# A change to a kernel

A Trainium2 kernel in raw Bass. Each change is traced through the code before it is run; then its result is given, and at the end why.

## The inputs

From the reference program:

~~~python
D_MODEL = 1024
BATCH = 1
SEQ = 512
DEPTH = 1
CHUNK = 64
Q_BLOCK = 128
ROPE_THETA = 10000.0
EPS = 1e-6
GN_EPS = 1e-5
NEG_BIG = -1e30
A_HEADS = 8
A_HEAD_DIM = 64
IDX_HEADS = 8
IDX_DIM = 64
TOPK_MAX = 256
A_WIDTH = A_HEADS * A_HEAD_DIM
R_HEADS = 4
R_QK_DIM = 128
R_V_DIM = 256
R_WIDTH = R_HEADS * R_V_DIM
D_FF = 2816
PLE_DIM = 256
IN_SPLITS = (
    A_HEADS * A_HEAD_DIM,
    A_HEAD_DIM,
    A_HEAD_DIM,
    IDX_HEADS * IDX_DIM,
    IDX_DIM,
    IDX_HEADS,
    R_HEADS * R_QK_DIM,
    R_HEADS * R_QK_DIM,
    R_HEADS * R_V_DIM,
    R_HEADS * R_V_DIM,
    D_MODEL,
    D_MODEL,
)
IN_WIDTH = sum(IN_SPLITS)
N_MIXERS = 4
NORM_EPS = 1e-6
GLA_HEADS = 4
GLA_DK = D_MODEL // 2
GLA_DV = D_MODEL
GLA_RANK = 16
GLA_TAU = 16.0
GLA_CHUNK = 64
GLA_IN = 2 * GLA_DK + 2 * GLA_DV + GLA_RANK
RWKV_HEAD = 64
RWKV_HEADS = D_MODEL // RWKV_HEAD
RWKV_DECAY_RANK = 64
RWKV_A_RANK = 64
RWKV_GATE_RANK = 128
RWKV_GN_EPS = 64e-5
RWKV_SHIFT_MIXES = 6
SB_HEADS = 16
def setup_inputs(seed=0):
    out = dict(first_inputs(seed))
    for name, value in second_inputs(seed + 1).items():
        if name != "x":
            out[name + "_2"] = value
    return out
def setup_inputs(seed=0):
    import zlib
    import numpy as np
    out = dict(_drawn_inputs(seed))
    spreads = {}
    factors = {'ffn1_norm': 3.48,
     'ret_gn': 4.979,
     'ffn2_norm': 3.613,
     'ple_norm': 31.231,
     'l0_gla_out_norm_2': 5.097,
     'l0_norm2_2': 4.155,
     'l0_ffn_conv_b_2': 4.284,
     'final_norm_2': 8.376}
    for name, (base, spread) in spreads.items():
        noise = np.random.default_rng([zlib.crc32(name.encode()), seed]).standard_normal(out[name].shape)
        drawn = base * np.exp(spread * noise) if base else spread * noise
        out[name] = jnp.asarray(drawn.astype(out[name].dtype))
    for name, factor in factors.items():
        out[name] = (out[name] * factor).astype(out[name].dtype)
    return out
~~~

## The kernel

This version passes the check below. Parts that the changes do not touch are left out, as marked.

~~~python
from contextlib import ExitStack
import numpy as np
import concourse.bass as bass
from concourse import mybir
F32 = mybir.dt.float32
F32R = mybir.dt.float32r
I32 = mybir.dt.int32
ALU = mybir.AluOpType
ACT = mybir.ActivationFunctionType
AX_X = mybir.AxisListType.X
P = 128
S = 512
NT = S // P
D = 1024
KD = D // P
FF = 2816
KF = FF // P
CHUNK = 64
TOPK = min(256, S // 4)
TOPK_STEPS = 8
A_HEADS, A_DIM = 8, 64
AVW = A_DIM + A_HEADS
R_HEADS, R_QK, R_V = 4, 128, 256
G_HEADS, G_DK, G_DV, G_RANK, G_TAU = 4, 128, 256, 16, 16.0
PLE = 256
NORM_EPS, GN_EPS = 1e-6, 1e-5
NEG_BIG = -1e30
SCORE_MAX = 3.0e38
TAKEN = -3.0e38
RING = 4
BANKS = 4
SLAB = 8 * P
DOWN_SLABS = 3
DOWN_LAST = (KF - 2 * 8) * P
TWO_PI = 2.0 * np.pi
PI_A = 6.28125
PI_B = float(np.float32(np.floor((TWO_PI - PI_A) * 2 ** 21) / 2 ** 21))
PI_C = float(np.float32(TWO_PI - PI_A - PI_B))
PI_MAX = 3.1415925
VECTORS = [("ffn1_norm", KD), ("mix_norm", KD), ("ret_gn", KD), ("ffn2_norm", KD), ("ple_norm", KD),
           ("final_norm", KD), ("l0_norm1", KD), ("gla_out_norm", KD), ("l0_norm2", KD), ("final_norm_2", KD),
           ("b_alpha", 4), ("conv_w0", 2 * KF), ("conv_w1", 2 * KF), ("conv_w2", 2 * KF), ("conv_b", 2 * KF)]
COL = {name: sum(n for _, n in VECTORS[:i]) for i, (name, _) in enumerate(VECTORS)}
NCOLS = sum(n for _, n in VECTORS)
C_ID, C_MASK, C_INV_A, C_INV_R, C_SGN_A, C_SGN_R, NCONST = 0, P, P + CHUNK, P + CHUNK + 1, P + CHUNK + 2, P + CHUNK + 3, P + CHUNK + 4
MIX = [("rg", 0, 0),
# ... lines 47 to 90 left out
PLE_STEPS = [("pgate", 0), ("pgate", 1), ("pproj", 0), ("pproj", 1)] + [("pgate", m) for m in range(2, KD)]
GLA = [("alow",), ("gv", 0), ("alpha",), ("gk", 0), ("cum",), ("gq", 0), ("gpre", 0), ("gv", 1), ("gsc", 0),
# ... lines 93 to 99 left out
PROJECTS = {"avw": (1, 1), "rv": (2, 2), "rg": (1, 1), "kk": (1, 1), "iq": (1, 1), "rq": (1, 1), "rk": (1, 1),
# ... lines 101 to 103 left out
GATES = ("rg", "ga", "gb", "pgate", "gr")
ROPE = ("kk", "iq", "aq", "rq", "rk")
class Plan:
    def __init__(self):
        self.slabs = self.tiles = self.mids = 0
        self.release = []
        self.width = []
        self.first = {}
    def up(self, name):
        self.first[name] = (self.slabs, self.tiles)
        for _ in range(2 * KF):
            self.tiles += 1
            self.release.append(("tile", self.tiles))
            self.width.append(SLAB)
        self.slabs += 2 * KF
    def down(self, name):
        self.first[name] = (self.slabs, self.tiles)
        for _ in range(KD):
            self.tiles += 1
            for s in range(DOWN_SLABS - 1):
                self.mids += 1
                self.release.append(("mid", self.mids))
                self.width.append(SLAB)
            self.release.append(("tile", self.tiles))
            self.width.append(DOWN_LAST)
        self.slabs += KD * DOWN_SLABS
    def steps(self, name, steps):
        self.first[name] = (self.slabs, self.tiles)
        for step in steps:
            slabs, tiles = PROJECTS.get(step[0], (0, 0))
            self.first[step] = (self.slabs, self.tiles)
            self.tiles += tiles
            for _ in range(slabs):
                self.release.append(("tile", self.tiles))
                self.width.append({"avw": KD * AVW, "alow": KD * G_RANK}.get(step[0], SLAB))
            self.slabs += slabs
def layer_program(nc, A, out):
    plan = Plan()
# ... lines 142 to 150 left out
    N = plan.slabs
    with ExitStack() as ctx:
        def sb(name, shape, dt=F32, on=ctx):
            return on.enter_context(nc.sbuf_tensor(name, shape, dt))
        def sem(name):
            return ctx.enter_context(nc.semaphore(name))
# ... lines 157 to 162 left out
        tmp = sb("tmp", [P, 6, S])
        side = sb("side", [P, 2, S])
        ssum = sb("ssum", [P, S])
        rstd = sb("rstd", [P, S])
        ones = sb("ones", [P, P])
        cols = sb("cols", [P, NCOLS])
        consts = sb("consts", [P, NCONST])
        eps = sb("eps", [P, 2])
        rstd_tok = sb("rstd_tok", [P, NT])
        small = sb("small", [P, 176])
        gate_t, up_t, sq = tmp[:, 0:2, :], tmp[:, 2:4, :], tmp[:, 4:6, :]
        gres, ssum2 = side[:, 0, :], side[:, 1, :]
        pt = sq
        cos_a, sin_a = side[:, 0, :], side[:, 1, :]
        neg_max, row_sum, row_max, row_inv = (small[:, c:c + 16] for c in (16, 32, 64, 80))
        v_mean = small[:, 56:64]
        top8 = small[:, 168:176]
        head_sq, head_root, head_x, head_rstd = (small[:, c:c + 16] for c in (96, 112, 128, 144))
        ident = consts[:, C_ID:C_ID + P]
        with ExitStack() as region:
            hid_hi = sb("hid_hi", [P, KF, S], F32R, region)
            hid_lo = sb("hid_lo", [P, KF, S], F32R, region)
        with ExitStack() as region:
            yr_hi = sb("yr_hi", [P, KD, S], F32R, region)
            yr_lo = sb("yr_lo", [P, KD, S], F32R, region)
# ... lines 188 to 191 left out
                bias = sb("bias", [P, NT * (NT + 1) // 2 * P], F32, inner)
# ... lines 193 to 230 left out
        acc = ctx.enter_context(nc.psum_tensor("acc", [P, BANKS, S], F32))
        aux = ctx.enter_context(nc.psum_tensor("aux", [P, 4, S], F32))
# ... lines 233 to 245 left out
        tile_freed = sem("tile_freed")
        u_hi_ready = sem("u_hi_ready")
        u_ready = sem("u_ready")
        sq_ready = sem("sq_ready")
        sq_added = sem("sq_added")
        stat_done = sem("stat_done")
        ms2_ready = sem("ms2_ready")
        root_ready = sem("root_ready")
        rstd_ready = sem("rstd_ready")
        dve_step = sem("dve_step")
# ... lines 256 to 284 left out
        ry_done = sem("ry_done")
        ry_sq = sem("ry_sq")
        ry_sum = sem("ry_sum")
        var_ready = sem("var_ready")
        ry_freed = sem("ry_freed")
        yr_ready = sem("yr_ready")
        split_in = sem("split_in")
        split_hi = sem("split_hi")
        split_ready = sem("split_ready")
        p_split = sem("p_split")
        h_updated = sem("h_updated")
        out_ready = sem("out_ready")
        al_ln = sem("al_ln")
        al_ready = sem("al_ready")
        gd_ready = sem("gd_ready")
        ge_ready = sem("ge_ready")
        gqk_ready = sem("gqk_ready")
        gke_done = sem("gke_done")
        gke_ready = sem("gke_ready")
        gs_done = sem("gs_done")
        gsc_ready = sem("gsc_ready")
        gkv_done = sem("gkv_done")
        gst_ready = sem("gst_ready")
        go_sq = sem("go_sq")
        gon_ready = sem("gon_ready")
        gt_done = sem("gt_done")
        branch_b = [gated_b[:, :], side[:, 0, :], side[:, 1, :], ssum[:, :]]
        SQ = [0, 8, 16, 24, 32, 48, 56, 64]
# ... lines 313 to 329 left out
        FFNS = 3
        def nth(steps, step):
            return steps.index(step)
        def gates_before(step):
            before = {"rg": 1, "ga": 1, "gb": 1, "pgate": 2, "gr": 2}[step[0]]
            return before * KF + nth(gate_steps, step)
# ... lines 336 to 339 left out
        TABLES = [(C_INV_A, 0.25, cos_a, None), (C_INV_A, 0.0, sin_a, C_SGN_A),
                  (C_INV_R, 0.25, up_t[:, 0, :], None), (C_INV_R, 0.0, up_t[:, 1, :], C_SGN_R)]
        GATES_FFN = [0, KF + nth(gate_steps, ("pgate", 0)), 2 * KF + len(gate_steps)]
# ... lines 343 to 345 left out
        def probs_of(b, hd):
            n = (b + 1) * P
            return probs[:, probs_at[b] + hd * n:probs_at[b] + (hd + 1) * n]
        def state_bank(c):
            at = (c // 2) % 2 * G_DV
            return aux[:, c // 4 * 2 + c % 2, at:at + G_DV]
        def blk(b):
            return slice(b * P, (b + 1) * P)
        def load_count(n):
            return 16 * (n // RING + 1)
        block = ctx.enter_context(nc.Block())
        @block.sync
        def _(sp):
            def load(n, src):
                if n >= RING:
                    sp.wait_ge(lo_ready, n - RING + 1)
                sp.dma_start(w_raw[:, n % RING, 0:plan.width[n]], src).then_inc(raw_loaded[n % RING], 16)
            def load_up(name, w, first=0):
                n0 = plan.first[name][0]
                with sp.Fori(first // RING, 2 * KF // RING) as i:
                    for j in range(RING):
                        sp.wait_ge(lo_ready, i * RING + (n0 + j - RING + 1))
                        sp.dma_start(w_raw[:, (n0 + j) % RING, :], w[i * RING + j]).then_inc(raw_loaded[(n0 + j) % RING], 16)
            def load_down(name, w):
                n0 = plan.first[name][0]
                with sp.Fori(0, 2) as i:
                    for j in range(4 * DOWN_SLABS):
                        width, at = plan.width[n0 + j], (j % DOWN_SLABS) * SLAB
                        sp.wait_ge(lo_ready, i * (4 * DOWN_SLABS) + (n0 + j - RING + 1))
                        sp.dma_start(w_raw[:, (n0 + j) % RING, 0:width],
                                     w[i * 4 + j // DOWN_SLABS][:, at:at + width]).then_inc(raw_loaded[(n0 + j) % RING], 16)
# ... lines 377 to 390 left out
            def load_mix(upto):
                while loaded[0] < min(upto, mix_end):
                    n = loaded[0]
                    load(n, A["w_avw"] if n == avw else A["w_mix"][n - mix0 - (n > avw)])
                    loaded[0] += 1
# ... lines 396 to 398 left out
            for step in MIX:
                n, t = plan.first[step]
                load_mix(n + 6)
                if step[0] in ROPE:
                    z = nth(rope_steps, step)
                    half = 64 if step[0] in ("rq", "rk") else 32
                    sp.wait_ge(tile_freed, t + 1)
                    for g in range(P // half):
                        to, of = g * half, (g ^ 1) * half
                        sp.dma_start(up_t[to:to + half, z % 2, :], gate_t[of:of + half, z % 2, :]).then_inc(swapped[z % 2], 16)
                if step == ("rot", "kk"):
                    sp.wait_ge(rope_ready, 1)
                    for rows in (slice(0, 64), slice(64, 128)):
                        sp.dma_start(ikd[rows, :], wts[0:64, 0:S]).then_inc(keys_copied, 16)
                        sp.dma_start(akd[rows, :], wts[64:128, 0:S]).then_inc(keys_copied, 16)
                if step[0] == "ry" and step[1] + 1 < R_HEADS:
                    sp.wait_ge(rw_ready, NT * (step[1] + 1))
                    sp.dma_start(dec[:, :], A["decay"][step[1] + 1]).then_inc(dec_loaded, 16)
            load_up("up2", A["w_up2"])
            load_down("down2", A["w_down2"])
            ple0 = plan.first["ple"][0]
            for n in range(ple0, ple0 + 4):
                load(n, A["w_ple"][n - ple0])
            sp.wait_ge(tile_done, plan.first["ple"][1])
            sp.dma_start(p_raw[:, :, :], A["pT"]).then_inc(ple_loaded, 16)
            for n in range(ple0 + 4, plan.first["gla"][0]):
                load(n, A["w_ple"][n - ple0])
            gla0 = plan.first["gla"][0]
            load(gla0, A["w_alow"])
            for n in range(gla0 + 1, gla0 + RING):
                load(n, A["w_gla"][n - gla0 - 1])
            sp.wait_ge(h_updated, KD)
            sp.dma_start(walpha[0:G_RANK, :], A["w_alpha"]).then_inc(ple_loaded, 16)
            for n in range(gla0 + RING, plan.first["up3"][0]):
                load(n, A["w_gla"][n - gla0 - 1])
            load_up("up3", A["w_up3"])
            load_down("down3", A["w_down3"])
            for c in range(KD):
                sp.wait_ge(out_ready, c + 1)
                sp.dma_start(out[c], h[:, c, :]).then_inc(out_stored, 16)
            sp.wait_ge(out_stored, 16 * KD)
        @block.gpsimd
        def _(pool):
            pool.memset(ones[:, :], 1.0).then_inc(consts_set, 1)
            pool.memset(eps[:, 0:1], NORM_EPS).then_inc(consts_set, 1)
            pool.memset(eps[:, 1:2], GN_EPS).then_inc(consts_set, 1)
            def lo_part(slot, width, count):
                pool.wait_ge(hi_ready, count)
                pool.tensor_tensor(w_lo[:, slot, 0:width], w_raw[:, slot, 0:width], w_hi[:, slot, 0:width].bitcast(F32),
                                   ALU.subtract).then_inc(lo_ready, 1)
            def lo_run(n0, n1):
                rounds = (n1 - n0) // RING
                if rounds:
                    with pool.Fori(0, rounds) as i:
                        for j in range(RING):
                            lo_part((n0 + j) % RING, SLAB, i * RING + (n0 + j + 1))
                for n in range(n0 + rounds * RING, n1):
                    lo_part(n % RING, SLAB, n + 1)
            def lo_down(n0):
                with pool.Fori(0, 2) as i:
                    for j in range(4 * DOWN_SLABS):
                        lo_part((n0 + j) % RING, plan.width[n0 + j], i * (4 * DOWN_SLABS) + (n0 + j + 1))
            def rotate(of):
# ... lines 462 to 465 left out
                x, y = gate_t[:, z % 2, :], up_t[:, z % 2, :]
                pool.wait_ge(tile_freed, plan.first[of][1] + 1)
                if kind in ("rq", "rk") and of[1]:
                    pool.wait_ge(rs_done, NT * of[1])
# ... lines 470 to 472 left out
                pool.wait_ge(swapped[z % 2], 16 * sum(2 if s[0] in ("rq", "rk") else 4 for s in rope_steps[z % 2:z + 1:2]))
                pool.tensor_tensor(y, y, sin, ALU.mult).then_inc(rotated, 1)
                pool.wait_ge(rotated, z + 1)
                pool.tensor_tensor(dst, dst, y, ALU.add).then_inc(rope_ready, 1)
            def at(name):
                return plan.first[name][0]
# ... lines 479 to 481 left out
            for step in MIX:
# ... lines 483 to 486 left out
                if step[0] == "rv":
                    for i in range(2):
                        pool.wait_ge(mean_ready, 2 * step[1] + i + 1)
                        part, mean = rv[:, step[1] % 2, 2 * i:2 * i + 2, :], v_mean[:, 4 * (step[1] % 2) + 2 * i:4 * (step[1] % 2) + 2 * i + 2]
                        pool.tensor_tensor(part, part, mean.unsqueeze(2).to_broadcast([P, 2, R_V]), ALU.add).then_inc(rv_ready, 1)
                if step[0] == "rlo":
                    for half in range(2):
                        pool.wait_ge(split_hi, nth(split_steps, (step, half)) + 1)
                        c = 2 * step[1] + half
                        pool.tensor_tensor(yr_lo[:, c, :], y_sq[:, half, :], yr_hi[:, c, :].bitcast(F32), ALU.subtract).then_inc(yr_ready, 1)
                if step[0] == "rot":
                    rotate(step[1:])
            lo_run(at("up2"), at("down2"))
            lo_down(at("down2"))
            lo_run(at("ple"), at("gla"))
            lo_part(at("gla") % RING, plan.width[at("gla")], at("gla") + 1)
            lo_run(at("gla") + 1, at("down3"))
            lo_down(at("down3"))
        @block.scalar
        def _(act):
            done = [0]
            def hi_part(slot, width, count, used):
                act.wait_ge(raw_loaded[slot], count)
                if used is not None:
                    act.wait_ge(used[0], used[1])
                act.activation(w_hi[:, slot, 0:width], w_raw[:, slot, 0:width], ACT.Copy).then_inc(hi_ready, 1)
            def split_slabs(upto):
                while done[0] < min(upto, N):
                    n = done[0]
                    used = None
                    if n >= RING:
                        kind, count = plan.release[n - RING]
                        used = (tile_done if kind == "tile" else slab_used, count)
                    hi_part(n % RING, plan.width[n], load_count(n), used)
                    done[0] += 1
            def norm_chunk(k, c, gain, tile=None):
                if tile is not None:
                    act.wait_ge(tile_freed, tile + 1)
                if gain is not None:
                    act.activation(u_hi[:, c, :], h[:, c, :], ACT.Copy, scale=gain).then_inc(u_hi_ready, 1)
                e = SQ[k] + c
                if e >= 2:
                    act.wait_ge(sq_added, e - 1)
                act.activation(sq[:, e % 2, :], h[:, c, :], ACT.Square).then_inc(sq_ready, 1)
            def root(k):
                act.wait_ge(stat_done, k + 1)
                act.activation(sq[:, 1, :], aux[:, 0, :], ACT.Sqrt, bias=eps[:, 0:1], scale=1.0 / D).then_inc(root_ready, 1)
            def ffn_up(f, name):
                n0, t0 = plan.first[name]
                def pair(b, i2, i4, split_a, split_b):
                    split_a()
                    act.wait_ge(tile_freed, i4 + (t0 + 2 * b + 1))
                    act.activation(gate_t[:, b, :], gate_t[:, b, :], ACT.Silu).then_inc(gate_act, 1)
                    act.wait_ge(prod_ready, i2 + (f * KF + b + 1))
                    act.activation(hid_hi[:, i2 + b, :], up_t[:, b, :], ACT.Copy).then_inc(prod_hi, 1)
                    split_b()
                rounds = KF // 2
                with act.Fori(0, rounds - 1) as i:
                    for b in range(2):
                        def ahead(j):
                            n = n0 + RING + j
                            hi_part(n % RING, SLAB, i * 16 + load_count(n), (tile_done, i * 4 + (t0 + j + 1)))
                        pair(b, i * 2, i * 4, lambda: ahead(2 * b), lambda: ahead(2 * b + 1))
                done[0] = n0 + 4 * rounds
                for b in range(2):
                    p = 2 * (rounds - 1) + b
                    pair(b, 2 * (rounds - 1), 4 * (rounds - 1), lambda: split_slabs(n0 + 2 * p + 5), lambda: split_slabs(n0 + 2 * p + 6))
            def conv_up(f, name):
                n0, t0 = plan.first[name]
                def conv_col(vector, i2, p, part):
                    return cols[:, bass.ds(i2 + (COL[vector] + part * KF + p), 1)]
                def last_tap(part, dst, i2, p):
                    act.wait_ge(tile_freed, i2 * 2 + (t0 + 2 * p + part + 1))
                    act.activation(dst, (z_gate, z_up)[part][:, 2:2 + S], ACT.Identity, scale=conv_col("conv_w2", i2, p, part),
                                   bias=conv_col("conv_b", i2, p, part)).then_inc(conv_tap, 1)
                def hidden_hi(i2, p):
                    act.wait_ge(prod_ready, i2 + (f * KF + p + 1))
                    act.activation(hid_hi[:, i2 + p, :], conv_v, ACT.Copy).then_inc(prod_hi, 1)
                def gate(i2, p):
                    act.wait_ge(conv_done, i2 * 2 + (2 * p + 1))
                    act.activation(y_gate[p % 2], y_gate[p % 2], ACT.Silu).then_inc(gate_act, 1)
                def pair(i2, p, split_a, split_b, first=False):
                    last_tap(0, y_gate[p % 2], i2, p)
                    split_a()
                    if not first:
                        hidden_hi(i2, p - 1)
                    last_tap(1, y_up, i2, p)
                    split_b()
                    gate(i2, p)
                pair(0, 0, lambda: split_slabs(n0 + RING + 1), lambda: split_slabs(n0 + RING + 2), True)
                rounds = KF // 2 - 1
                with act.Fori(0, rounds) as i:
                    for p in (1, 2):
                        def ahead(j):
                            n = n0 + RING + j
                            hi_part(n % RING, SLAB, i * 16 + load_count(n), (tile_done, i * 4 + (t0 + j + 1)))
                        pair(i * 2, p, lambda: ahead(2 * p), lambda: ahead(2 * p + 1))
                done[0] = n0 + RING + 2 * (2 * rounds + 1)
                pair(0, KF - 1, lambda: split_slabs(n0 + RING + 2 * KF - 1), lambda: split_slabs(n0 + RING + 2 * KF))
                hidden_hi(0, KF - 1)
            def ffn_down(name, k, gain):
                n0, t0 = plan.first[name]
                for m in range(KD):
                    if m < KD - 1:
                        split_slabs(n0 + DOWN_SLABS * (m + 1) + RING)
                    norm_chunk(k, m, gain(m), t0 + m)
                    if m == KD - 1:
                        split_slabs(n0 + DOWN_SLABS * (m + 1) + RING)
                    if name == "down1" and 1 <= m <= len(TABLES):
                        table(m - 1)
            def table(i):
                dst, scale = TABLES[i][2:]
                act.wait_ge(angle_ready, i + 1)
                act.activation(dst, gate_t[:, 1, :], ACT.Sin, scale=1.0 if scale is None else consts[:, scale:scale + 1]).then_inc(table_ready, 1)
            def split_to_hi(step, half, dst, src):
                act.wait_ge(split_in, nth(made_steps, (step, half)) + 1)
                act.activation(dst, src, ACT.Copy).then_inc(split_hi, 1)
            def col(name, c):
                return cols[:, COL[name] + c:COL[name] + c + 1]
            split_slabs(1)
            act.wait_ge(vec_loaded, 16)
            for c in range(KD):
                act.wait_ge(x_loaded[c], 16)
                act.activation(u_hi[:, c, :], h[:, c, :], ACT.Copy, scale=col("ffn1_norm", c)).then_inc(u_hi_ready, 1)
            split_slabs(2)
            for c in range(KD):
# ... lines 613 to 620 left out
            ffn_down("down1", 1, lambda m: col("mix_norm", m))
            act.wait_ge(stat_done, 2)
            act.activation(small[:, 0:NT], aux[:, 1, 0:NT], ACT.Sqrt, bias=eps[:, 0:1], scale=1.0 / D)
            act.activation(sq[:, 1, :], aux[:, 0, :], ACT.Sqrt, bias=eps[:, 0:1], scale=1.0 / D).then_inc(root_ready, 1)
# ... lines 625 to 683 left out
            def gla_squares(m):
                act.wait_ge(h_updated, m + 1)
                for e, scale in ((0, 1.0), (1, col("final_norm", m))):
                    act.wait_ge(sq_added, SQ[4] + 2 * m + e - 1)
                    act.activation(sq[:, e, :], h[:, m, :], ACT.Square, scale=scale).then_inc(sq_ready, 1)
            def gla_hi(c):
                act.wait_ge(h_updated, c + 1)
                act.activation(u_hi[:, c, :], h[:, c, :], ACT.Copy, scale=small[:, 48 + c:49 + c]).then_inc(u_hi_ready, 1)
# ... lines 692 to 715 left out
            for step in GLA:
# ... lines 717 to 730 left out
                elif kind == "gpre":
# ... lines 732 to 735 left out
                    act.activation(gate_t[:, 0, :], gcum[:, r, :], ACT.Exp, scale=1.0 / G_TAU).then_inc(ge_ready, 1)
                    act.activation(gate_t[:, 1, :], gcum[:, r, :], ACT.Exp, scale=-1.0 / G_TAU).then_inc(ge_ready, 1)
                    act.wait_ge(gd_ready, r + 1)
                    act.activation(up_t[:, 0, :], up_t[:, 0, :], ACT.Exp, scale=1.0 / G_TAU).then_inc(ge_ready, 1)
                elif kind == "gsc":
                    r = step[1]
                    act.wait_ge(gke_done, r + 1)
                    if r:
                        act.wait_ge(gkv_done, 7 * r)
                    act.activation(gket[:, :, :], aux[:, 3, :].rearrange("p (a b) -> p a b", a=NT), ACT.Copy).then_inc(gke_ready, 1)
                elif kind == "gout":
                    r = step[1]
# ... lines 748 to 754 left out
                    act.activation(head_root[:, NT * r:NT * (r + 1)], head_sq[:, NT * r:NT * (r + 1)], ACT.Sqrt,
                                   bias=eps[:, 0:1], scale=1.0 / G_DV).then_inc(root_ready, 1)
                elif kind == "gr":
                    act.wait_ge(tile_freed, t + 1)
                    act.activation(gkq[:, step[1] % 2, :], gkq[:, step[1] % 2, :], ACT.Silu).then_inc(gate_act, 1)
                elif kind == "gt":
                    split_to_hi(step, 0, gy_hi[:, step[1], :], up_t[:, step[1] % 2, :])
                elif kind == "gwout":
                    norm_chunk(5, step[1], col("l0_norm2", step[1]), t)
                split_slabs(n + PROJECTS.get(kind, (0, 0))[0] + RING)
            root(9)
            conv_up(2, "up3")
            ffn_down("down3", 6, lambda m: None)
            root(10)
        @block.vector
        def _(dve):
            step_no = [0]
            def link(ins):
                step_no[0] += 1
                ins.then_inc(dve_step, 1)
                dve.wait_ge(dve_step, step_no[0])
            def col(name, c):
                return cols[:, COL[name] + c:COL[name] + c + 1]
            def norm_chunk(k, c, gain):
                if gain is not None:
                    u_lo_chunk(k, c, gain)
                e = SQ[k] + c
                dve.wait_ge(sq_ready, e + 1)
                add_squares(ssum, e, c == 0)
            def u_lo_chunk(k, c, gain):
                dve.wait_ge(u_hi_ready, KD * k + c + 1)
                dve.scalar_tensor_tensor(u_lo[:, c, :], h[:, c, :], gain, u_hi[:, c, :].bitcast(F32),
                                         ALU.mult, ALU.subtract).then_inc(u_ready, 1)
            def add_squares(total, e, first):
                if first:
                    dve.tensor_copy(total[:, :], sq[:, e % 2, :]).then_inc(sq_added, 1)
                else:
                    dve.wait_ge(sq_added, e)
                    dve.tensor_tensor(total[:, :], total[:, :], sq[:, e % 2, :], ALU.add).then_inc(sq_added, 1)
            def inverse_root(dst, ms, scale, epsilon, x, root):
                link(dve.tensor_scalar(x, ms, scale, epsilon, ALU.mult, ALU.add))
                return newton(dst, x, root)
            def newton(dst, x, root):
                link(dve.reciprocal(root, root))
                link(dve.tensor_tensor(x, x, root, ALU.mult))
                link(dve.tensor_tensor(x, x, root, ALU.mult))
                link(dve.tensor_scalar(x, x, -0.5, 1.5, ALU.mult, ALU.add))
                return dve.tensor_tensor(dst, x, root, ALU.mult)
            def rstd_of_norm(roots, count):
                dve.wait_ge(root_ready, roots)
                inverse_root(rstd[:, :], aux[:, 0, :], 1.0 / D, NORM_EPS, sq[:, 0, :], sq[:, 1, :]).then_inc(rstd_ready, 1)
                dve.wait_ge(rstd_ready, count)
            def ffn_up(f, name):
                t0 = plan.first[name][1]
                with dve.Fori(0, KF // 2) as i:
                    for b in range(2):
                        dve.wait_ge(tile_done, i * 4 + (t0 + 2 * b + 1))
                        dve.tensor_tensor(gate_t[:, b, :], acc[:, (t0 + 2 * b) % BANKS, :], rstd[:, :], ALU.mult).then_inc(tile_freed, 1)
                        dve.wait_ge(tile_done, i * 4 + (t0 + 2 * b + 2))
                        dve.tensor_tensor(up_t[:, b, :], acc[:, (t0 + 2 * b + 1) % BANKS, :], rstd[:, :], ALU.mult).then_inc(tile_freed, 1)
                        dve.wait_ge(gate_act, i * 2 + (GATES_FFN[f] + b + 1))
                        dve.wait_ge(tile_freed, i * 4 + (t0 + 2 * b + 2))
                        dve.tensor_tensor(up_t[:, b, :], gate_t[:, b, :], up_t[:, b, :], ALU.mult).then_inc(prod_ready, 1)
                        dve.wait_ge(prod_hi, i * 2 + (f * KF + b + 1))
                        dve.tensor_tensor(hid_lo[:, i * 2 + b, :], up_t[:, b, :], hid_hi[:, i * 2 + b, :].bitcast(F32),
                                          ALU.subtract).then_inc(hid_ready, 1)
            def conv_up(f, name):
                t0 = plan.first[name][1]
                dve.memset(z_gate[:, 0:2], 0.0)
                dve.memset(z_up[:, 0:2], 0.0)
                def conv_col(vector, i2, p, part):
                    return cols[:, bass.ds(i2 + (COL[vector] + part * KF + p), 1)]
                def evict(part, i2, p):
                    c = 2 * p + part
                    dve.wait_ge(tile_done, i2 * 2 + (t0 + c + 1))
                    if p:
                        dve.wait_ge(conv_done, i2 * 2 + (c - 1))
                    dve.tensor_tensor((z_gate, z_up)[part][:, 2:2 + S], acc[:, (t0 + c) % BANKS, :], rstd[:, :], ALU.mult).then_inc(tile_freed, 1)
                def taps(part, y, i2, p):
                    z, c = (z_gate, z_up)[part], 2 * p + part
                    dve.wait_ge(conv_tap, i2 * 2 + (c + 1))
                    dve.scalar_tensor_tensor(y, z[:, 1:1 + S], conv_col("conv_w1", i2, p, part), y, ALU.mult, ALU.add).then_inc(conv_step, 1)
                    dve.wait_ge(conv_step, i2 * 2 + (c + 1))
                    dve.scalar_tensor_tensor(y, z[:, 0:S], conv_col("conv_w0", i2, p, part), y, ALU.mult, ALU.add).then_inc(conv_done, 1)
                def product(i2, p):
                    dve.wait_ge(gate_act, i2 + (GATES_FFN[f] + p + 1))
                    dve.wait_ge(conv_done, i2 * 2 + (2 * p + 2))
                    if p:
                        dve.wait_ge(hid_ready, i2 + (2 * KF + 2 + p))
                    dve.tensor_tensor(conv_v, y_gate[p % 2], y_up, ALU.mult).then_inc(prod_ready, 1)
                def hidden_lo(i2, p):
                    dve.wait_ge(prod_hi, i2 + (f * KF + p + 1))
                    dve.tensor_tensor(hid_lo[:, i2 + p, :], conv_v, hid_hi[:, i2 + p, :].bitcast(F32), ALU.subtract).then_inc(hid_ready, 1)
                def pair(i2, p):
                    evict(0, i2, p)
                    taps(1, y_up, i2, p - 1)
                    product(i2, p - 1)
                    evict(1, i2, p)
                    taps(0, y_gate[p % 2], i2, p)
                    hidden_lo(i2, p - 1)
                evict(0, 0, 0)
                evict(1, 0, 0)
                taps(0, y_gate[0], 0, 0)
                with dve.Fori(0, KF // 2 - 1) as i:
                    for p in (1, 2):
                        pair(i * 2, p)
                pair(0, KF - 1)
                taps(1, y_up, 0, KF - 1)
                product(0, KF - 1)
                hidden_lo(0, KF - 1)
            def table(i):
                inv, quarter = TABLES[i][:2]
                angle, turns = gate_t[:, 1, :], rstd[:, :]
                if i == 0:
                    dve.wait_ge(pos_loaded, 16)
                    dve.wait_ge(consts_loaded, 16)
                else:
                    dve.wait_ge(table_ready, i)
                link(dve.tensor_scalar(angle, gate_t[:, 0, :].bitcast(I32), consts[:, inv:inv + 1], None, ALU.mult))
                link(dve.tensor_scalar(turns.bitcast(I32), angle, 1.0 / TWO_PI, quarter, ALU.mult, ALU.add))
                link(dve.tensor_copy(turns, turns.bitcast(I32)))
                for part in (PI_A, PI_B, PI_C):
                    link(dve.scalar_tensor_tensor(angle, turns, -part, angle, ALU.mult, ALU.add))
                link(dve.tensor_scalar(angle, angle, quarter * TWO_PI, PI_MAX, ALU.add, ALU.min))
                dve.tensor_scalar(angle, angle, -PI_MAX, None, ALU.max).then_inc(angle_ready, 1)
            def ffn_down(name, k, gain, half):
                t0 = plan.first[name][1]
                for m in range(KD):
                    dve.wait_ge(tile_done, t0 + m + 1)
                    dve.scalar_tensor_tensor(h[:, m, :], acc[:, (t0 + m) % BANKS, :], half, h[:, m, :],
                                             ALU.mult, ALU.add).then_inc(tile_freed, 1)
                    norm_chunk(k, m, gain(m))
                    if name == "down1" and m < len(TABLES):
                        table(m)
            def lo_part(step, half, dst, src, hi):
                dve.wait_ge(split_hi, nth(split_steps, (step, half)) + 1)
                dve.tensor_tensor(dst, src, hi.bitcast(F32), ALU.subtract).then_inc(split_ready, 1)
            dve.wait_ge(vec_loaded, 16)
            for c in range(KD):
                u_lo_chunk(0, c, col("ffn1_norm", c))
            for c in range(KD):
                norm_chunk(0, c, None)
            rstd_of_norm(1, 1)
            ffn_up(0, "up1")
# ... lines 899 to 904 left out
            for step in MIX:
# ... lines 906 to 910 left out
                if kind == "avw":
                    dve.tensor_tensor(y_sq[0:AVW, 0, :], bank[0:AVW, :], rstd[0:AVW, :], ALU.mult).then_inc(tile_freed, 1)
                elif kind == "avt":
                    dve.wait_ge(avt_done, 1)
# ... lines 915 to 1047 left out
            def ple_add(m):
                dve.wait_ge(gate_act, gates_before(("pgate", m)) + 1)
                link(dve.tensor_tensor(gate_t[:, m % 2, :], gate_t[:, m % 2, :], proj[:, m, :], ALU.mult))
                dve.tensor_tensor(h[:, m, :], h[:, m, :], gate_t[:, m % 2, :], ALU.add).then_inc(h_updated, 1)
            def gla_lo(c):
                dve.wait_ge(u_hi_ready, KD * 4 + c + 1)
                dve.scalar_tensor_tensor(u_lo[:, c, :], h[:, c, :], small[:, 48 + c:49 + c], u_hi[:, c, :].bitcast(F32),
                                         ALU.mult, ALU.subtract).then_inc(u_ready, 1)
            def ple_squares(m):
                for e, total in ((0, ssum), (1, ssum2)):
                    dve.wait_ge(sq_ready, SQ[4] + 2 * m + e + 1)
                    add_squares(total, SQ[4] + 2 * m + e, m == 0)
# ... lines 1060 to 1100 left out
            for step in GLA:
# ... lines 1102 to 1163 left out
                elif kind == "gout":
                    r = step[1]
                    for i in range(2):
                        dve.wait_ge(tile_done, t + i + 1)
                        dve.tensor_copy(go[:, r, 2 * i:2 * i + 2, :], acc[:, (t + i) % BANKS, :].rearrange("p (a b) -> p a b", a=2)).then_inc(tile_freed, 1)
                elif kind == "gn":
                    r = step[1]
                    four = slice(NT * r, NT * (r + 1))
                    dve.wait_ge(root_ready, 11 + r)
                    link(inverse_root(head_rstd[:, four], head_sq[:, four], 1.0 / G_DV, NORM_EPS, head_x[:, four], head_root[:, four]))
                    for tt in range(NT):
                        ins = dve.tensor_scalar(go[:, r, tt, :], go[:, r, tt, :], head_rstd[:, NT * r + tt:NT * r + tt + 1], None, ALU.mult)
                    ins.then_inc(gon_ready, 1)
                elif kind == "gr":
                    if step[1] == 0:
                        dve.wait_ge(gqk_ready, G_HEADS)
                    dve.tensor_tensor(gkq[:, step[1] % 2, :], bank, rstd[:, :], ALU.mult).then_inc(tile_freed, 1)
                elif kind == "gt":
                    c = step[1]
                    dve.wait_ge(gt_done, c + 1)
                    dve.wait_ge(gate_act, gates_before(("gr", c)) + 1)
                    dve.scalar_tensor_tensor(up_t[:, c % 2, :], aux[:, 2 + c % 2, :], col("gla_out_norm", c), gkq[:, c % 2, :],
                                             ALU.mult, ALU.mult).then_inc(split_in, 1)
                    lo_part(step, 0, gy_lo[:, c, :], up_t[:, c % 2, :], gy_hi[:, c, :])
                elif kind == "gwout":
                    m = step[1]
                    dve.tensor_tensor(h[:, m, :], bank, h[:, m, :], ALU.add).then_inc(tile_freed, 1)
                    norm_chunk(5, m, col("l0_norm2", m))
            rstd_of_norm(15, 6)
            conv_up(2, "up3")
            ffn_down("down3", 6, lambda m: None, 1.0)
            rstd_of_norm(16, 7)
            for c in range(KD):
                dve.scalar_tensor_tensor(h[:, c, :], h[:, c, :], col("final_norm_2", c), rstd[:, :], ALU.mult, ALU.mult).then_inc(out_ready, 1)
        @block.tensor
        def _(pe):
            free_when = {}
            def claim(bank):
                if bank in free_when:
                    pe.wait_ge(*free_when[bank])
            def slabs_ready(n):
                pe.wait_ge(lo_ready, n + 1)
            def free_bank(t):
                if t >= BANKS:
                    pe.wait_ge(tile_freed, t - BANKS + 1)
                return acc[:, t % BANKS, :]
            def mm3(o, w, x_hi, x_lo, first, last):
                slot, columns = w
                pe.matmul(o, w_lo[:, slot, columns], x_hi, start=first, stop=False)
                pe.matmul(o, w_hi[:, slot, columns], x_lo, start=False, stop=False)
                return pe.matmul(o, w_hi[:, slot, columns], x_hi, start=False, stop=last)
            def sums(k):
                pe.wait_ge(sq_added, SQ[k + 1])
                claim(0)
                last = pe.matmul(aux[:, 0, :], ones[:, :], ssum[:, :], start=True, stop=True)
                if k == 4:
                    claim(1)
                    pe.matmul(aux[:, 1, :], ones[:, :], ssum2, start=True, stop=True)
                if k in (1, 4):
                    claim(1 if k == 1 else 2)
                    for i, total in enumerate((ssum, ssum2) if k == 4 else (ssum,)):
                        for tt in range(NT):
                            last = pe.matmul(aux[:, 1 if k == 1 else 2, i * NT + tt:i * NT + tt + 1], total[:, blk(tt)], ones[:, 0:1], start=True, stop=True)
                last.then_inc(stat_done, 1)
                for bank in range(3):
                    free_when[bank] = (rstd_ready, k + 1)
            def fm_tile(t, blocks, x_hi, x_lo, ready=None):
                o = free_bank(t)
                seen = None
                for k, (n, b) in enumerate(blocks):
                    if n != seen:
                        slabs_ready(n)
                        seen = n
                    if ready is not None:
                        pe.wait_ge(*ready(k))
                    last = mm3(o, (n % RING, blk(b)), x_hi[:, k, :], x_lo[:, k, :], k == 0, k == len(blocks) - 1)
                last.then_inc(tile_done, 1)
            def token_tiles(t, n, width, per_tile, per_slab):
                for i in range(NT // per_tile):
# ... lines 1243 to 1253 left out
            def ffn_up(k, name):
                n0, t0 = plan.first[name]
                for j in range(RING):
                    fm_tile(t0 + j, [(n0 + j, b) for b in range(KD)], u_hi, u_lo, (lambda c: (u_ready, KD * k + c + 1)) if j == 0 else None)
                    if j == (1 if k == 0 else 0):
                        sums(k)
                with pe.Fori(1, 2 * KF // RING) as i:
                    for j in range(RING):
                        pe.wait_ge(lo_ready, i * RING + (n0 + j + 1))
                        pe.wait_ge(tile_freed, i * RING + (t0 + j - BANKS + 1))
                        for b in range(KD):
                            last = mm3(acc[:, (t0 + j) % BANKS, :], ((n0 + j) % RING, blk(b)), u_hi[:, b, :], u_lo[:, b, :], b == 0, b == KD - 1)
                        last.then_inc(tile_done, 1)
            def ffn_down(f, name):
                n0, t0 = plan.first[name]
                with pe.Fori(0, 2) as i:
                    for m in range(4):
                        o = acc[:, (t0 + m) % BANKS, :]
                        pe.wait_ge(tile_freed, i * 4 + (t0 + m - BANKS + 1))
                        for k in range(KF):
                            j = DOWN_SLABS * m + k // 8
                            if k % 8 == 0:
                                pe.wait_ge(lo_ready, i * (4 * DOWN_SLABS) + (n0 + j + 1))
                            if k == 0 or k >= KF - 4:
                                pe.wait_ge(hid_ready, HIDDEN[f] - KF + max(k + 1, KF - 4))
                            last = mm3(o, ((n0 + j) % RING, blk(k % 8)), hid_hi[:, k, :], hid_lo[:, k, :], k == 0, k == KF - 1)
                            if k % 8 == 7:
                                last.then_inc(slab_used, 1)
                        last.then_inc(tile_done, 1)
            HIDDEN = [KF, 2 * KF, 3 * KF + 2]
# ... lines 1284 to 1363 left out
                    def turn(g):
                        parity, kt = groups[g]
                        claim((base + g) % 2)
                        if parity == 0 and kt == 0:
                            pe.wait_ge(p_ready, A_HEADS * (nth(attend_steps, step) + 1))
                        for i in range(4):
                            last = pe.transpose(aux[:, (base + g) % 2, blk(i)], probs_of(b, 2 * i + parity)[:, blk(kt)], ident)
                        last.then_inc(pt_done, 1)
                        free_when[(base + g) % 2] = (pt_ready, base + g + 1)
# ... lines 1373 to 1403 left out
            for step in GLA:
# ... lines 1405 to 1439 left out
                elif kind == "gkv":
# ... lines 1441 to 1443 left out
                    for c in range(7):
                        tt, rows = c // 2, slice((c % 2) * CHUNK, (c % 2 + 1) * CHUNK)
                        bank = c // 4 * 2 + c % 2
                        if c in (0, 1, 4, 5):
                            claim(bank)
                        pe.matmul(state_bank(c), gket[rows, tt, :], gvt[rows, r % 2, tt, :], start=True, stop=True).then_inc(gkv_done, 1)
                        free_when[bank] = (gst_ready, 7 * r + c + 1)
                elif kind == "gout":
# ... lines 1452 to 1467 left out
                    c = step[1]
                    pe.wait_ge(gon_ready, c // 2 + 1)
                    claim(2 + c % 2)
                    for tt in range(NT):
                        last = pe.transpose(aux[:, 2 + c % 2, blk(tt)], go[:, c // 2, tt, blk(c % 2)], ident)
                    last.then_inc(gt_done, 1)
                    free_when[2 + c % 2] = (split_in, nth(made_steps, (step, 0)) + 1)
                elif kind == "gwout":
                    fm_tile(t, [(n, b) for b in range(KD)], gy_hi, gy_lo,
                            (lambda c: (split_ready, nth(lo_steps, (("gt", c), 0)) + 1)) if step[1] == 0 else None)
            ffn_up(5, "up3")
            ffn_down(2, "down3")
            sums(6)
def _blocks(w):
    k, m = w.shape
    return w.reshape(k // P, P, m // P, P).transpose(2, 1, 0, 3).reshape(m // P, P, k)
def _moving(w):
    k, m = w.shape
    return w.reshape(k // P, P, m).transpose(1, 0, 2).reshape(P, k // P * m)
def _pairs(a, b):
    return np.stack([_blocks(a), _blocks(b)], 1).reshape(-1, P, a.shape[0])
def _halves(w):
    return _moving(w).reshape(P, 2, SLAB).transpose(1, 0, 2)
def _shape_constants():
    consts = np.zeros((P, NCONST), np.float32)
# ... lines 1493 to 1505 left out
def kernel(**inputs):
# ... lines 1507 to 1517 left out
    tiles = {k: _blocks(z[k]) for k in ("aq", "iq", "rq", "rk", "rg", "ga", "gb", "kk")}
# ... lines 1519 to 1545 left out
    def columns(v):
        return v.reshape(-1, P).T
# ... lines 1548 to 1575 left out
    for name, v in arrays.items():
        v = np.ascontiguousarray(v)
        feeds[f"in_{name}"] = v
        A[name] = nc.dram_tensor(f"in_{name}", v.shape, mybir.dt.from_np(v.dtype), kind="ExternalInput").ap()
    out = nc.dram_tensor("out_xT", (KD, P, S), F32, kind="ExternalOutput").ap()
# ... lines 1581 to 1584 left out
~~~

## The check

Each version is built for the chip and then run in the instruction-level simulator with its race detector on. The run must end, and the outputs must be finite and agree with the reference within bounds. A version can fail by a data race, a semaphore race, a deadlock, NaN or inf, wrong values, a read of memory that it has not written, or a refusal by the build. The simulator fills memory that was never written with NaN and refuses most reads of bytes that still belong to an earlier tile.

## Change 1, to the kernel above

~~~diff
--- before.py
+++ after.py
@@ -29,6 +29,8 @@
 TAKEN = -3.0e38
 RING = 4
 BANKS = 4
+POOL_OUT = (0, 1)
+OUT_ORDER = (2, 3, 0, 4, 5, 1, 6, 7)
 SLAB = 8 * P
 DOWN_SLABS = 3
 DOWN_LAST = (KF - 2 * 8) * P
@@ -172,6 +174,7 @@
         small = sb("small", [P, 176])
         gate_t, up_t, sq = tmp[:, 0:2, :], tmp[:, 2:4, :], tmp[:, 4:6, :]
         gres, ssum2 = side[:, 0, :], side[:, 1, :]
+        diag = side[:, 1, :]
         pt = sq
         cos_a, sin_a = side[:, 0, :], side[:, 1, :]
         neg_max, row_sum, row_max, row_inv = (small[:, c:c + 16] for c in (16, 32, 64, 80))
@@ -294,6 +297,11 @@
         p_split = sem("p_split")
         h_updated = sem("h_updated")
         out_ready = sem("out_ready")
+        out_pool = sem("out_pool")
+        diag_ready = sem("diag_ready")
+        rstd_spread = sem("rstd_spread")
+        rstd_copied = sem("rstd_copied")
+        gained = sem("gained")
         al_ln = sem("al_ln")
         al_ready = sem("al_ready")
         gd_ready = sem("gd_ready")
@@ -433,8 +441,11 @@
                 load(n, A["w_gla"][n - gla0 - 1])
             load_up("up3", A["w_up3"])
             load_down("down3", A["w_down3"])
-            for c in range(KD):
-                sp.wait_ge(out_ready, c + 1)
+            for i, c in enumerate(OUT_ORDER):
+                if c in POOL_OUT:
+                    sp.wait_ge(out_pool, POOL_OUT.index(c) + 1)
+                else:
+                    sp.wait_ge(out_ready, sum(1 for o in OUT_ORDER[:i + 1] if o not in POOL_OUT))
                 sp.dma_start(out[c], h[:, c, :]).then_inc(out_stored, 16)
             sp.wait_ge(out_stored, 16 * KD)
         @block.gpsimd
@@ -502,6 +513,10 @@
             lo_part(at("gla") % RING, plan.width[at("gla")], at("gla") + 1)
             lo_run(at("gla") + 1, at("down3"))
             lo_down(at("down3"))
+            pool.wait_ge(gained, len(POOL_OUT))
+            pool.wait_ge(rstd_copied, 1)
+            for c in POOL_OUT:
+                pool.tensor_tensor(h[:, c, :], h[:, c, :], rstd[:, :], ALU.mult).then_inc(out_pool, 1)
         @block.scalar
         def _(act):
             done = [0]
@@ -589,6 +604,11 @@
                 for m in range(KD):
                     if m < KD - 1:
                         split_slabs(n0 + DOWN_SLABS * (m + 1) + RING)
+                    if name == "down3" and m == KD - 1:
+                        act.wait_ge(sq_ready, SQ[6] + len(POOL_OUT))
+                        for c in POOL_OUT:
+                            act.activation(h[:, c, :], h[:, c, :], ACT.Copy, scale=col("final_norm_2", c)).then_inc(gained, 1)
+                        act.activation(small[:, 4:5], eps[:, 0:1], ACT.Sqrt)
                     norm_chunk(k, m, gain(m), t0 + m)
                     if m == KD - 1:
                         split_slabs(n0 + DOWN_SLABS * (m + 1) + RING)
@@ -765,7 +785,10 @@
             root(9)
             conv_up(2, "up3")
             ffn_down("down3", 6, lambda m: None)
-            root(10)
+            act.wait_ge(stat_done, 11)
+            act.activation(small[:, 0:NT], aux[:, :, 0], ACT.Sqrt, bias=eps[:, 0:1], scale=1.0 / D).then_inc(root_ready, 1)
+            act.wait_ge(rstd_spread, 2)
+            act.activation(rstd[:, :], acc[:, 1, :], ACT.Copy).then_inc(rstd_copied, 1)
         @block.vector
         def _(dve):
             step_no = [0]
@@ -883,7 +906,8 @@
                     dve.wait_ge(tile_done, t0 + m + 1)
                     dve.scalar_tensor_tensor(h[:, m, :], acc[:, (t0 + m) % BANKS, :], half, h[:, m, :],
                                              ALU.mult, ALU.add).then_inc(tile_freed, 1)
-                    norm_chunk(k, m, gain(m))
+                    if name != "down3" or m < KD - 1:
+                        norm_chunk(k, m, gain(m))
                     if name == "down1" and m < len(TABLES):
                         table(m)
             def lo_part(step, half, dst, src, hi):
@@ -1192,9 +1216,15 @@
             rstd_of_norm(15, 6)
             conv_up(2, "up3")
             ffn_down("down3", 6, lambda m: None, 1.0)
-            rstd_of_norm(16, 7)
-            for c in range(KD):
-                dve.scalar_tensor_tensor(h[:, c, :], h[:, c, :], col("final_norm_2", c), rstd[:, :], ALU.mult, ALU.mult).then_inc(out_ready, 1)
+            dve.wait_ge(root_ready, 16)
+            link(dve.tensor_scalar(small[:, 8:8 + NT], aux[:, :, 0], 1.0 / D, NORM_EPS, ALU.mult, ALU.add))
+            link(newton(rstd_tok[:, :], small[:, 8:8 + NT], small[:, 0:NT]))
+            dve.tensor_tensor(diag.rearrange("p (a b) -> p a b", a=NT), ident.unsqueeze(1).to_broadcast([P, NT, P]),
+                              rstd_tok[:, :].unsqueeze(2).to_broadcast([P, NT, P]), ALU.mult).then_inc(diag_ready, 1)
+            dve.wait_ge(rstd_spread, 1)
+            for c in OUT_ORDER:
+                if c not in POOL_OUT:
+                    dve.scalar_tensor_tensor(h[:, c, :], h[:, c, :], col("final_norm_2", c), acc[:, 0, :], ALU.mult, ALU.mult).then_inc(out_ready, 1)
         @block.tensor
         def _(pe):
             free_when = {}
@@ -1227,6 +1257,18 @@
                 last.then_inc(stat_done, 1)
                 for bank in range(3):
                     free_when[bank] = (rstd_ready, k + 1)
+            def final_sums():
+                pe.wait_ge(sq_added, SQ[7] - 1)
+                for tt in range(NT):
+                    pe.matmul(aux[:, tt, 0:1], ssum[:, blk(tt)], ones[:, 0:1], start=True, stop=False)
+                pe.wait_ge(sq_ready, SQ[7])
+                for tt in range(NT):
+                    last = pe.matmul(aux[:, tt, 0:1], sq[:, (SQ[7] - 1) % 2, blk(tt)], ones[:, 0:1], start=False, stop=True)
+                last.then_inc(stat_done, 1)
+                pe.wait_ge(tile_freed, plan.tiles)
+                pe.wait_ge(diag_ready, 1)
+                for i in range(2):
+                    pe.matmul(acc[:, i, :], ones[:, :], diag, start=True, stop=True).then_inc(rstd_spread, 1)
             def fm_tile(t, blocks, x_hi, x_lo, ready=None):
                 o = free_bank(t)
                 seen = None
@@ -1477,7 +1519,7 @@
                             (lambda c: (split_ready, nth(lo_steps, (("gt", c), 0)) + 1)) if step[1] == 0 else None)
             ffn_up(5, "up3")
             ffn_down(2, "down3")
-            sums(6)
+            final_sums()
 def _blocks(w):
     k, m = w.shape
     return w.reshape(k // P, P, m // P, P).transpose(2, 1, 0, 3).reshape(m // P, P, k)
~~~

### Trace

1. Hunks.
- Constants `POOL_OUT = (0, 1)`, `OUT_ORDER = (2, 3, 0, 4, 5, 1, 6, 7)`.
- `diag = side[:, 1, :]`, aliasing `ssum2`, `sin_a`, `branch_b[2]`.
- Semaphores `out_pool`, `diag_ready`, `rstd_spread`, `rstd_copied`, `gained`.
- SP: stores in `OUT_ORDER`, waiting on `out_pool` or `out_ready`.
- Pool: `h[:, 0:2] *= rstd` after `gained`, `rstd_copied`.
- ACT in `down3`, m = 7: gain applied in place to `h[:, 0]`, `h[:, 1]`; a Sqrt into `small[:, 4:5]`.
- ACT: `root(10)` replaced by Sqrt of `aux[:, :, 0]` into `small[:, 0:4]`, then copy `acc[:, 1, :]` to `rstd`.
- DVE: `norm_chunk` skipped for `down3`, m = 7.
- DVE tail: `small[:, 8:12]`, `rstd_tok`, `diag`, scaling by `acc[:, 0, :]`.
- PE: `final_sums` writes `aux[:, tt, 0:1]`, `acc[:, 0:2, :]`, and replaces `sums(6)`.

2. Counts. `SQ[6] = 56`, `SQ[7] = 64`. ACT squares chunks e = 56..63, so `sq_ready` ends at 64. DVE adds only e = 56..62, so `sq_added` ends at 63, which is the `SQ[7] - 1` PE waits for. ACT's last square waits `sq_added >= 62`, reachable. PE reads `sq[:, 63 % 2 = 1]` after `sq_ready >= 64`, the slot chunk 7 wrote. `ssum` holds chunks 0..6, so the sum is complete.

3. `stat_done >= 11` looks wrong against `sums(k)`, k = 0..6, which gives 7 increments. The passing code resolves it: `root(10)` waited `k + 1 = 11` for the increment from `sums(6)`, and `root(9)` waited 10 for `sums(5)`. Four further increments lie in omitted lines. `final_sums` supplies the eleventh. `root_ready` likewise goes from 15 to 16, matching `dve.wait_ge(root_ready, 16)`.

4. Dropped claims. `sums` called `claim(0)`; `final_sums` writes four `aux` banks with none. Can an old reader still be on them? The first matmul waits `sq_added >= 63`, incremented by DVE in `down3`. The printed earlier DVE readers (`aux[:, 0, :]` in `rstd_of_norm(15, 6)`, `aux[:, 2 + c % 2]` in `gt`) precede DVE's own waits on `rstd_ready` and `split_hi`. ACT's readers (`root(9)`, the `gsc` copy) increment `root_ready` and `gke_ready`, and DVE waited `root_ready >= 15` before `down3`. Those chains reach `sq_added` 63.

5. Accumulation. `aux[:, tt]` is 512 fp32, one 2 KiB bank, so each tt has its own bank. The Trainium skill, PSUM — Partial Sum Buffer, states that a first-of-group matmul clears the written bits only in its own bank and quadrants. The four `start=True` matmuls therefore leave each other's bits set, and the `start=False` pass adds. Result: `aux[p, tt, 0]` is the sum of squares of token tt·128 + p.

6. Two engines on `aux[:, :, 0]`. ACT reads after `stat_done` 11 and increments `root_ready` on completion; DVE reads after 16. The reads do not overlap. Each instruction has one PSUM input.

7. In-place gain on `h[:, 0]`, `h[:, 1]`. Readers to finish first: the squares of chunks 0 and 1. `act.wait_ge(sq_ready, 58)` covers e = 56, 57, and those followed `tile_freed`, the DVE write of `h`. With `gain(m)` None there is no `u_hi` or `u_lo` reader. `col` is defined later in the ACT block but before `ffn_down("down3", ...)` is called, so the name resolves. Pool reads these chunks only after `gained >= 2`.

8. The Sqrt `small[:, 4:5]` from `eps`. Its ACT neighbours are the gain copies and the square of chunk 7, neither touching `small`. The later write `small[:, 0:NT]` covers columns 0..3, and DVE uses 8..11. The printed views start at column 16. `small[:, 0:4]` had an earlier ACT write at the mix norm, followed by many waited increments. Whether the omitted PLE code uses columns 4..11 is left out; any such use precedes the GLA and `up3` waits. `eps` has been read by ACT at every earlier root.

9. DVE tail. `link` orders the `tensor_scalar`, each `newton` step and the final `rstd_tok` write before the `diag` product. `newton` gets x = ms/D + eps and root = sqrt of the same, so `rstd_tok[p, tt]` is that token's inverse root. `diag[p, a, b] = ident[p, b] · rstd_tok[p, a]`, shape [128, 4, 128], both inputs from partition 0. Is `side[:, 1, :]` free? The printed users are `table` in `down1`, the mix, `ple_squares` and `sums(4)`. The conv buffers `z_gate`, `y_up`, `conv_v` are declared in omitted lines; an alias would be finished at `hid_ready`, which PE waits for in `down3` before the `tile_done` counts DVE waits on.

10. Spread matmul. `ones.T @ diag` gives `out[m, a·128 + b] = rstd_tok[b, a]`, the inverse root of token a·128 + b on every partition, 512 columns, one bank. Operands are F32 like `ssum`. `pe.wait_ge(tile_freed, plan.tiles)` asks for the eviction of the last tile, t0 + 7, counted t0 + 8 = `plan.tiles` with `down3` last in the plan as PE and SP run it. All `acc` banks are then drained.

11. Readers of `acc`. `rstd_spread` is incremented only by PE, 1 then 2. The Trainium skill, TensorE: Matmul & The Clock Gate, states matmuls end in program order, so 1 means bank 0 is written. DVE reads bank 0 while PE writes bank 1 and ACT reads bank 1 after 2: different banks, no collision.

12. ACT overwrites `rstd`. Last readers are the `evict` products in `conv_up`, which increment `tile_freed`; the copy follows `rstd_spread` 2, after `tile_freed >= plan.tiles`. DVE's tail no longer reads `rstd`. Pool reads after `rstd_copied`. Its two products touch different chunks, SBUF only.

13. DVE scaling of chunks 2, 3, 4, 5, 6, 7 in place. The ACT squares must have read them. Chain: `sq_ready` 64 → PE second pass → `stat_done` 11 → `root_ready` 16 → DVE. DVE's own write of `h[:, 7]` is covered through `tile_freed`, which ACT waited on before that square. One PSUM tensor input, scalar pointer in SBUF.

14. Stores. i = 0, c = 2: `out_ready` 1; c = 3: 2; c = 0: `out_pool` 1; c = 4: 3; c = 5: 4; c = 1: `out_pool` 2; c = 6: 5; c = 7: 6. DVE emits 2, 3, 4, 5, 6, 7 in that order, six increments from one queue. `out_pool` comes from Pool alone; the Trainium skill, GPSIMD Engine Reference, ties completion to all eight cores, each in order. Eight stores give 128 = `16 * KD`.

15. Cycles. PE needs `sq_ready` 64, which needs `tile_freed` t0 + 8 from DVE's last add, issued with no wait on ACT. The gain block waits only on ACT's own count 58. `rstd_ready` 7 is no longer produced; its waiter left with `rstd_of_norm(16, 7)`, and `final_sums` makes no claim.

16. Weighing. No step reached a fault. The riskiest new access is the unclaimed write to four `aux` banks, closed by `pe.wait_ge(sq_added, SQ[7] - 1)`; next is the in-place gain, closed by `act.wait_ge(sq_ready, SQ[6] + len(POOL_OUT))`. Remaining doubt lies in omitted uses of `small` and `side`. The forecast is a pass.

Verdict before the run: it passes the check (chance of passing: 82 in 100).

### Result

The version passed the check. It also gave the right result on a Trainium2 chip.

## Why change 1 passed

A near version failed with a data race:

~~~text
PsumBankConflict: PSUM bank conflict (core 0): Activation READ(aux) and the earlier DVE READ(aux) both use PSUM bank 4, partitions 0-31, and nothing orders them: the earlier instruction is DVE instruction #1212 and engine Activation is only synchronized with DVE instructions through #1211.
[cut]
~~~

From that version to this one:

~~~diff
--- before.py
+++ after.py
@@ -788,6 +788,6 @@
             act.wait_ge(stat_done, 11)
             act.activation(small[:, 0:NT], aux[:, :, 0], ACT.Sqrt, bias=eps[:, 0:1], scale=1.0 / D).then_inc(root_ready, 1)
-            act.wait_ge(rstd_spread, 1)
-            act.activation(rstd[:, :], acc[:, 0, :], ACT.Copy).then_inc(rstd_copied, 1)
+            act.wait_ge(rstd_spread, 2)
+            act.activation(rstd[:, :], acc[:, 1, :], ACT.Copy).then_inc(rstd_copied, 1)
         @block.vector
         def _(dve):
@@ -1217,7 +1217,6 @@
             conv_up(2, "up3")
             ffn_down("down3", 6, lambda m: None, 1.0)
-            dve.wait_ge(stat_done, 11)
+            dve.wait_ge(root_ready, 16)
             link(dve.tensor_scalar(small[:, 8:8 + NT], aux[:, :, 0], 1.0 / D, NORM_EPS, ALU.mult, ALU.add))
-            dve.wait_ge(root_ready, 16)
             link(newton(rstd_tok[:, :], small[:, 8:8 + NT], small[:, 0:NT]))
             dve.tensor_tensor(diag.rearrange("p (a b) -> p a b", a=NT), ident.unsqueeze(1).to_broadcast([P, NT, P]),
@@ -1269,5 +1268,6 @@
                 pe.wait_ge(tile_freed, plan.tiles)
                 pe.wait_ge(diag_ready, 1)
-                pe.matmul(acc[:, 0, :], ones[:, :], diag[:, :], start=True, stop=True).then_inc(rstd_spread, 1)
+                for i in range(2):
+                    pe.matmul(acc[:, i, :], ones[:, :], diag, start=True, stop=True).then_inc(rstd_spread, 1)
             def fm_tile(t, blocks, x_hi, x_lo, ready=None):
                 o = free_bank(t)
~~~

The tightest place is `aux[:, :, 0]`, which the ACT Sqrt and the DVE `tensor_scalar` both read across the same four banks. The Trainium skill, PSUM — Partial Sum Buffer, states the rule: two engines on one bank and quadrant at once collide, read against read included. The message applies the same rule.

`dve.wait_ge(root_ready, 16)` keeps it right. It stands before the DVE read, and `root_ready` reaches 16 only when the Sqrt completes. The near version had `dve.wait_ge(stat_done, 11)` there and the `root_ready` wait after the read. Both engines were released by `stat_done` 11 with nothing between them, which matches "Activation READ(aux) and the earlier DVE READ(aux)". The message prints no source line, so #1212 is likely that `tensor_scalar`. The original kernel was protected in the same way: `rstd_of_norm` waits on `root_ready` before reading `aux[:, 0, :]`.

The near version also had ACT copy `acc[:, 0, :]` after `rstd_spread` 1, while DVE reads that bank on the same count. The printed message names only `aux`, so no run shown here bears that conflict out. Here PE writes banks 0 and 1, and ACT reads `acc[:, 1, :]` after `act.wait_ge(rstd_spread, 2)`.

The trace in hindsight. Step 6 decided it: ACT increments `root_ready` on completion and DVE reads `aux[:, :, 0]` only after 16. Step 11 closed the matching risk on `acc`. No step that the verdict rests on is false. Step 15 is wrong in one phrase: DVE's last add is not issued "with no wait on ACT", since DVE first passes the `sq_ready` 63 wait of `norm_chunk` for m = 6. ACT makes that square before the gain block, so there is still no cycle.

Step 16 ranked the unclaimed `aux` write and the in-place gain as riskiest; the near version broke at step 6's pair of reads, which step 16 did not list.

Step 3 inferred four `stat_done` increments from left-out lines. Steps 4, 8, 9 and 10 leaned on left-out lines for other `aux` readers, `small`, `side` and the order of the plan. The simulator run met no race, deadlock or wrong value there, and the chip run gave the right result.

To carry over. When a change has ScalarE and VectorE both read one PSUM bank and quadrant, check that one engine waits, directly or through another engine, until the other's read is complete, and not only that both wait on the matmul's semaphore; otherwise check that each engine reads its own bank or quadrant.
